# A change to a kernel

A Trainium2 kernel in raw Bass. Each change is traced through the code before it is run; then its result is given, and at the end why.

## The inputs

From the reference program:

~~~python
D_MODEL = 1024
BATCH = 1
SEQ = 1024
DEPTH = 1
DEC_BATCH = 8
DEC_SEQ = 1
PAST_LEN = 512
PAGE_SIZE = 128
N_META = 16
N_HEADS = 16
N_KV_HEADS = 4
HEAD_DIM = 64
ATTN_WIDTH = N_HEADS * HEAD_DIM
IDX_HEADS = 4
IDX_DIM = 64
TOP_K_MAX = 256
Q_BLOCK = 128
D_INNER = 2 * D_MODEL
SSD_HEAD_DIM = 64
SSD_HEADS = D_INNER // SSD_HEAD_DIM
SSD_GROUPS = 4
HEADS_PER_GROUP = SSD_HEADS // SSD_GROUPS
D_STATE = 128
CONV_W = 4
CONV_DIM = D_INNER + 2 * SSD_GROUPS * D_STATE
CHUNK = 128
D_FF = ((8 * D_MODEL // 3 + 127) // 128) * 128
EPS = 1e-6
IN_SPLITS = (ATTN_WIDTH, N_KV_HEADS * HEAD_DIM, N_KV_HEADS * HEAD_DIM, IDX_HEADS * IDX_DIM, IDX_DIM, IDX_HEADS,
             D_INNER, CONV_DIM, SSD_HEADS, D_MODEL, D_MODEL)
IN_COLS = sum(IN_SPLITS)
kernel_name = "hybrid_dsa_ssd_macaron_step"
~~~

The reference program's inputs, by name, type and shape:

~~~text
x_prompt: float32 [1, 1024, 1024]
x_sample: float32 [8, 1, 1024]
cache_k: float32 [1, 40, 128, 4, 64]
cache_v: float32 [1, 40, 128, 4, 64]
cache_kidx: float32 [1, 40, 128, 64]
state_ssm: float32 [1, 8, 32, 64, 128]
state_conv: float32 [1, 8, 3, 3072]
page_table: int32 [8, 4]
meta_tokens: float32 [16, 1024]
g_ffn1: float32 [1, 1024]
w_ffn1_gate: float32 [1, 1024, 2816]
w_ffn1_up: float32 [1, 1024, 2816]
w_ffn1_down: float32 [1, 2816, 1024]
g_mix: float32 [1, 1024]
w_in: float32 [1, 1024, 9060]
g_q: float32 [1, 64]
g_k: float32 [1, 64]
conv_w: float32 [1, 4, 3072]
conv_b: float32 [1, 3072]
dt_bias: float32 [1, 32]
a_log: float32 [1, 32]
d_skip: float32 [1, 32]
g_ssd_norm: float32 [1, 2048]
w_attn_out: float32 [1, 1024, 1024]
w_ssd_out: float32 [1, 2048, 1024]
w_o: float32 [1, 1024, 1024]
g_ffn2: float32 [1, 1024]
w_ffn2_gate: float32 [1, 1024, 2816]
w_ffn2_up: float32 [1, 1024, 2816]
w_ffn2_down: float32 [1, 2816, 1024]
~~~

## The kernel

This version passes the check below. Parts that the changes do not touch are left out, as marked.

~~~python
import functools
from contextlib import ExitStack
import concourse.bass as bass
from concourse import mybir
ALU = mybir.AluOpType
ACT = mybir.ActivationFunctionType
F32 = mybir.dt.float32
F32R = mybir.dt.float32r
BF16 = mybir.dt.bfloat16
I32 = mybir.dt.int32
U32 = mybir.dt.uint32
AX_X = mybir.AxisListType.X
P = 128
D = 1024
KD = D // P
META, SEQ, NS = 16, 1024, 8
L = META + SEQ
T = L + NS
# ... lines 19 to 21 left out
HD, NH, NKV = 64, 16, 4
TOPK = min(256, L // 4)
PAGES, PS = 4, 128
PAST = PAGES * PS
TOPK_S = min(256, (PAST + 1) // 4)
DI, DSTATE, SH, SG = 2048, 128, 32, 4
# ... lines 28 to 48 left out
class Chain:
    def __init__(self, eng, sem):
        self.eng, self.sem, self.n = eng, sem, 0
    def step(self, ins):
        ins.then_inc(self.sem, 1)
        self.n = self.n + 1
        return ins
    def run(self, ins):
        self.step(ins)
        self.settle()
    def settle(self):
        self.eng.wait_ge(self.sem, self.n)
def build(nc, A, O):
    ctx = ExitStack()
    with ctx:
        ctx.enter_context(nc.allow_non_contiguous_dma(reason="small parameter vectors"))
        def sem(name):
            return ctx.enter_context(nc.semaphore(name))
        BASE = 16512
        top = {}
        def at(name, shape, dt=F32, off=0):
            return nc.alloc_sbuf_tensor_at(name, shape, dt, offset=off)
# ... lines 71 to 73 left out
            def take(self, name, shape, dt=F32):
                n = 1
                for s in shape[1:]:
                    n *= s
                n = (n * (2 if dt == BF16 else 4) + 31) // 32 * 32
                t = at(name, shape, dt, self.cur)
                self.cur += n
                assert self.cur <= self.end, (name, self.cur - self.end)
                return t
        XB = KD * T * 4
# ... lines 84 to 86 left out
        R1 = r.cur
        X = r.take("X", [P, KD, T])
        wraw = r.take("wraw", [P, 2, 1024])
        WHI = r.cur
        whi = r.take("whi", [P, 2, 1024], F32R)
        wlo = r.take("wlo", [P, 2, 1024], F32R)
        ident = r.take("ident", [P, P])
# ... lines 94 to 96 left out
        delta8 = r.take("delta8", [P, NS, NS])
        hm = r.take("hm", [P, 2])
        rep = r.take("rep", [NS, P])
# ... lines 100 to 113 left out
        qis = r.take("qis", [P, 2, NS])
        kxs = r.take("kxs", [P, NS])
        kis = r.take("kis", [NS, 68])
        ksam = r.take("ksam", [NS, 256])
        vsam = r.take("vsam", [NS, 256])
# ... lines 119 to 122 left out
        hf = at("hf", [P, KD, T], F32, BASE + XB)
# ... lines 124 to 134 left out
        qT = at("qT", [P, KD, T], F32, R1)
# ... lines 136 to 172 left out
        SMP = a.cur
# ... lines 174 to 180 left out
        kout = at("kout", [P, NT, 256], F32, KOUT)
# ... lines 182 to 184 left out
        mb8 = a.take("mb8", [P, L], BF16)
# ... lines 186 to 188 left out
        NXB = DI // P
        xss = a.take("xss", [P, NB, NS])
        zss = a.take("zss", [P, NXB, NS])
        ys = a.take("ys", [P, NXB, NS])
# ... lines 193 to 199 stand in the diff
        k2lo = a.take("k2lo", [P, NKV, L], F32R)
        qs = a.take("qs", [P, 2, 2, KD, P], F32R)
        kgA_off = a.cur
        kgA = a.take("kgA", [P, HALFB, 256])
        kgB = at("kgB", [P, HALFB, 256], F32, R1 + XB)
        vg = at("vg", [P, NS * PAGES, 256], F32, BASE)
# ... lines 206 to 222 stand in the diff
        dt_t = at("dt_t", [SH, T], F32, SCR + T * 4)
        dl = at("dl", [SH, T], F32, SCR + 2 * T * 4)
        de = at("de", [SH, T], F32, SCR + 3 * T * 4)
        acsT = at("acsT", [SH, T], F32, SCR + 4 * T * 4)
        NCH = 1 + SEQ // P
        ttok = at("ttok", [P, NCH, TF], F32, ki2_off)
# ... lines 229 to 239 left out
        setA = ctx.enter_context(nc.psum_tensor("setA", [P, 3, 512], F32))
        setB = ctx.enter_context(nc.psum_tensor("setB", [P, 3, 512], F32))
        bankC = ctx.enter_context(nc.psum_tensor("bankC", [P, 512], F32))
        bankD = ctx.enter_context(nc.psum_tensor("bankD", [P, 512], F32))
        SETS = [setA, setB]
        CD = [bankC, bankD]
# ... lines 246 to 278 left out
        def load_tile(sp, n, half, slot, src, first=False):
# ... lines 280 to 344 left out
        for h in range(2):
            hs = slice(h * HD, (h + 1) * HD)
# ... lines 347 to 359 left out
        def act_rows(act):
# ... lines 361 to 365 left out
            for i, (dst, _, r0, n) in enumerate(ROWS):
                act.activation(dst[:, :], setB[:, 0, r0:r0 + n], ACT.Identity).then_inc(g1_loaded if i == 0 else rows_evac, 1)
            for h in range(2):
                hs = slice(h * HD, (h + 1) * HD)
# ... lines 370 to 373 left out
        def pe_rows(pe):
            pe.wait_ge(rows_loaded, 112)
            pe.transpose(setB[:, 0, 0:NROWS], vrows[:, :], ident[0:NROWS, 0:NROWS])
            pe.transpose(setB[:, 1, 0:NTAPS], trows[:, :], ident[0:NTAPS, 0:NTAPS]).then_inc(rows_T, 1)
# ... lines 378 to 393 left out
        def act_root(act, r, c):
            w = CH[c][1]
            act.wait_ge(ss_done, 3 * r + c + 1)
            act.activation(rt[:, c, 0:w], setB[:, c, 0:w], ACT.Sqrt, bias=eps[:, 0:1], scale=1.0 / D).then_inc(rt_done, 1)
# ... lines 398 to 423 left out
        def dve_scale(v, r, c, k):
            o, w = CH[c]
            ins = v.scalar_tensor_tensor(hf[:, k, o:o + w], X[:, k, o:o + w], NORMG[r][:, k:k + 1], rs[:, c, 0:w],
# ... lines 427 to 429 left out
        def dve_low(v, r, c):
            o, w = CH[c]
            for half in range(2):
                ks = slice(4 * half, 4 * half + 4)
                v.wait_ge(hr_done, 6 * r + 2 * c + half + 1)
                ins = v.tensor_tensor(hlo[:, ks, o:o + w], hf[:, ks, o:o + w], hhi[:, ks, o:o + w].bitcast(F32), ALU.subtract)
            ins.then_inc(h_ready, 1)
        def dve_norm(v, r, ch, first=0):
# ... lines 438 to 715 left out
        def pe_in(pe):
# ... lines 717 to 734 left out
            def index_scores(slot):
                for u in range(*IDX_SLOT[slot]):
                    t, h, o = IDX_UNITS[u]
                    pe.wait_ge(*((idx_relu, u - 1) if u >= 2 else (nrt_done, NU - 1 + u)))
                    hs = slice((h % 2) * HD, (h % 2) * HD + HD)
# ... lines 740 to 762 left out
        def act_in(act):
# ... lines 764 to 792 left out
            for j, (dst, k) in enumerate(HEADS):
                rows = SH if dst is dtT else P
# ... lines 795 to 812 left out
            def index_relu(slot):
                for u in range(*IDX_SLOT[slot]):
# ... lines 815 to 819 left out
                    act.activation(relu[0:qn, u % 2, 0:n], CD[u % 2][0:qn, 0:n], ACT.Relu).then_inc(idx_relu, 1)
            for j in range(2):
                for c, (o, w) in enumerate(CH):
                    act.wait_ge(gemm_done[j], 3 * (ORD_IN + 8) + c + 1)
                    act.activation(spill2[:, j, o:o + w], SETS[j][:, c, 0:w], ACT.Silu).then_inc(gemm_evac[j], 1)
# ... lines 825 to 849 left out
            def out(b):
                j = b % 2
                act.wait_ge(conv_done, b + 1)
                act.activation(cv[:, j, 0:L], cv[:, j, 0:L], ACT.Silu).then_inc(conv_silu, 1)
                act.wait_ge(conv_silu, b + 1)
                act.dma_start(xcD[b * P:(b + 1) * P, 0:L], cv[:, j, 0:L]).then_inc(slot_out[j], 16)
# ... lines 856 to 861 left out
        def spill_tile_pair(act, dst, func, q, m, i):
            for j in range(2):
                act.wait_ge(slot_out[j], m * 16)
                for c, (o, w) in enumerate(CH):
                    act.wait_ge(gemm_done[j], q * 3 + c + 1)
                    act.activation(spill[:, j, o:o + w], SETS[j][:, c, 0:w], func).then_inc(gemm_evac[j], 1)
                act.wait_ge(gemm_evac[j], q * 3 + 3)
                act.dma_start(dst[bass.ds(i * 256 + j * P, P), :], spill[:, j, :]).then_inc(slot_out[j], 16)
        def dve_in(v, ch):
            dve_norm(v, 1, ch, 1)
            dve_dt(v, ch)
            for t in range(NT + 1):
# ... lines 874 to 878 left out
                v.tensor_copy(vd, CD[t % 2][0:w, P:3 * P]).then_inc(tok_evac, 1)
# ... lines 880 to 905 left out
            for u, (t, h, o) in enumerate(IDX_UNITS):
# ... lines 907 to 911 left out
                else:
                    v.wait_ge(idx_acc, u)
                    v.scalar_tensor_tensor(dst, relu[0:qn, u % 2, 0:n], wi9[0:qn, t, h:h + 1], dst,
                                           ALU.mult, ALU.add).then_inc(idx_acc, 1)
# ... lines 916 to 947 left out
            def conv(b):
# ... lines 949 to 951 left out
                for tap in range(1, 4):
                    if tap > 1:
                        v.wait_ge(conv_step, 2 * b + tap - 1)
                    ins = v.scalar_tensor_tensor(out, xraw[:, j, 1 + tap:1 + tap + L], cw[:, b, tap:tap + 1], out,
# ... lines 956 to 968 left out
        GW = DI // SG
        HG = SH // SG
        GB = GW // P
        over = sem("phase_over")
# ... lines 973 to 980 stand in the diff
        s_done, s_masked, exp_done, o_done, o_evac, ot_done, ot_evac = (
            sem(n) for n in ("s_done", "s_masked", "exp_done", "o_done", "o_evac", "ot_done", "ot_evac"))
        pt_done = [sem("pt_doneC"), sem("pt_doneD")]
        pt_evac = [sem("pt_evacC"), sem("pt_evacD")]
        AU = [(t, pos) for t in range(NT) for pos in range(NH if t < NT - 1 else NKV)]
        UL = (NT - 1) * NH
        QP = P // 4
        tl_done, tl_evac = sem("tail_scores"), sem("tail_scores_evac")
        def query_tile(rows, t, h):
            if t < NT - 1:
                return qs[rows, t % 2, h, :, :]
            return qs[rows, t % 2, h, 0:2, :].rearrange("p c (g q) -> p (c g) q", q=QP)[:, :, 0:LAST]
# ... lines 993 to 1005 left out
        for t, _ in AU:
            DCOUNT.append(DCOUNT[-1] + sum(b for b, *_ in groups(t)))
# ... lines 1008 to 1014 stand in the diff
        a = Region(kgA_off, R1 - kgA_off)
        sconv = [a.take(f"sconv{i}", [NS * 3, HC]) for i in range(2)]
        csT = a.take("csT", [P, NB, NS * 3])
        ctmp = a.take("ctmp", [P, NB, NS])
        tailtok = [at("tailtok0", [24, HC], F32, WHI + 8192), at("tailtok1", [24, HC], F32, vtok_off)]
        a = Region(kgA_off, R1 - kgA_off)
        hs_ = a.take("hs", [P, 2, NXB, DSTATE])
        smb = a.take("smb", [P, 2, NXB, NS])
        bx = at("bx", [P, 2, NXB, DSTATE], F32, R1 + XB)
        bcb = at("bcb", [P, 2, 2 * SG * DSTATE], F32, WHI + 8192)
        hT = at("hT", [P, DI], F32, mboff)
# ... lines 1026 to 1032 left out
        h0_decayed, bx_ready, hn_ready, ys_done, ys_red, ys_ss, smp_in, ysr_ready, smp_norm = (
            sem("ssds_" + n) for n in ("decayed", "bx", "hn", "prod", "y", "ss", "in", "squares", "normed"))
        smp_act = sem("ssds_scalar_part")
        def sp_attn(sp):
# ... lines 1037 to 1045 left out
            sp.dma_start(zss[:, :, :], zD.rearrange("(b p) t -> p b t", p=P)[:, :, L:T]).then_inc(smp_loaded, 16)
# ... lines 1047 to 1076 left out
            for i in range(NS * PAGES):
                page_load(sp, kg_page(i), "cache_k", i, gathered)
            sp.wait_ge(prompt_over, 1)
            for i in range(NS * PAGES):
                page_load(sp, vg[:, i, :], "cache_v", i, v_gathered)
            sp.wait_ge(kt_evac, NT + 1)
            kp = O["k_prompt"][0, 0].rearrange("t h d -> t (h d)")
            sp.dma_start(kp[0:FULL, :].rearrange("(t p) f -> p t f", p=P), kout[:, 0:NT - 1, :]).then_inc(k_stored, 16)
            sp.dma_start(kp[FULL:L, :], kout[0:LAST, NT - 1, :]).then_inc(k_stored, 16)
            store(sp, O["k_sample"].rearrange("l b s h d -> (l b s) (h d)"), ksam[:, :])
# ... lines 1087 to 1095 stand in the diff
            page = sp.value_load(ptab[0:1, i:i + 1], min_val=0, max_val=src.shape[0] - 1)
            sp.dma_start(dst, src[bass.ds(page, 1), :, :].rearrange("a s f -> (a s) f")).then_inc(done, 16)
        def kg_page(i):
            return kgA[:, i, :] if i < HALFB else kgB[:, i - HALFB, :]
        def pool_attn(pool, ch):
            phase_over(pool, 0)
            def query_low(t):
                qn = QROWS[t]
                for h in range(2):
                    hs, other = slice(h * HD, h * HD + HD), slice((1 - h) * HD, (1 - h) * HD + HD)
                    pool.wait_ge(qs_hi, 2 * t + h + 1)
                    pool.tensor_tensor(query_tile(other, t, h), qT[hs, :, t * P:t * P + qn],
                                       query_tile(hs, t, h).bitcast(F32), ALU.subtract).then_inc(qs_ready, 1)
                    pool.wait_ge(qs_ready, 2 * t + h + 1)
            def taps():
# ... lines 1111 to 1114 left out
                for j, x_ in enumerate(srcs):
# ... lines 1116 to 1121 left out
                    pool.tensor_tensor(xss[:, :, :], xss[:, :, :], other, ALU.add).then_inc(cs_step, 1)
# ... lines 1123 to 1129 left out
            def sample_state(b):
                s = b % 2
                pool.wait_ge(h0_loaded[s], 16 * (b // 2) + 16)
                pool.tensor_tensor(hs_[:, s, :, :], hs_[:, s, :, :],
                                   smb[:, 1, :, b:b + 1].to_broadcast([P, NXB, DSTATE]), ALU.mult).then_inc(h0_decayed, 1)
# ... lines 1135 to 1137 left out
                pool.tensor_tensor(heads(bx[:, s, :, :]), by_group(0, s),
                                   smb[:, 0, :, b].rearrange("p (g k) -> p g k", g=SG).unsqueeze(3)
                                   .to_broadcast([P, SG, GB, DSTATE]), ALU.mult).then_inc(bx_ready, 1)
                pool.wait_ge(h0_decayed, b + 1)
                pool.wait_ge(bx_ready, b + 1)
                pool.tensor_tensor(hs_[:, s, :, :], hs_[:, s, :, :], bx[:, s, :, :], ALU.add).then_inc(hn_ready, 1)
# ... lines 1144 to 1151 left out
            for t in range(2, NT):
                pool.wait_ge(s_done, NH * (t - 1))
                query_low(t)
                if t == 2:
                    pool.wait_ge(tail_evac, 3)
                    pool.wait_ge(smp_act, 1)
# ... lines 1158 to 1161 left out
            dskb = dsk[:, :].unsqueeze(2).to_broadcast([P, NXB, NS])
            pool.wait_ge(ys_red, NS)
            ch.run(pool.tensor_tensor(ysr[:, :, :], xss[:, 0:NXB, :], dskb, ALU.mult))
            ch.run(pool.tensor_tensor(ys[:, :, :], ys[:, :, :], ysr[:, :, :], ALU.add))
            ch.run(pool.tensor_tensor(ys[:, :, :], ys[:, :, :], zss[:, :, :], ALU.mult))
            pool.tensor_tensor(ysr[:, :, :], ys[:, :, :], ys[:, :, :], ALU.mult).then_inc(ysr_ready, 1)
            pool.wait_ge(ysr_ready, 1)
            pool.wait_ge(prompt_over, 1)
            pool.memset(hT[:, :], 0.0).then_inc(hT_zero, 1)
# ... lines 1171 to 1176 stand in the diff
            def query(u):
                t, pos = AU[u]
                if t == NT - 1:
                    return qs[:, t % 2, pos % 2, pos // 2, :]
                return qs[:, t % 2, pos % 2, pos // 2, :]
            def tails():
                pe.wait_ge(o_evac, UL - 3)
                for g in range(NKV):
                    for k2 in (k2hi, k2lo):
                        mm = pe.matmul(setA[:, 2, g * LAST:(g + 1) * LAST], query(UL + g), k2[:, g, FULL:L],
# ... lines 1187 to 1235 left out
            def outputs(t):
                done = NH * (t + 1) + 2 if t < NT - 1 else len(AU)
                pe.wait_ge(o_evac, NH * (t + 1) if t < NT - 1 else len(AU))
# ... lines 1239 to 1260 left out
                if t and pos == 1:
                    outputs(t - 1)
            values(len(AU) - 1)
# ... lines 1264 to 1270 stand in the diff
                      start=True, stop=True).then_inc(ys_ss, 1)
            pe.wait_ge(s_rdy, 1)
            for b in range(NS + 1):
                if b < NS:
                    if b >= 2:
                        pe.wait_ge(s_idx_e, b - 1)
                    for pg in range(PAGES):
                        mm = pe.transpose(CD[b % 2][0:HD, pg * P:(pg + 1) * P], kidxg[:, b * PAGES + pg, :], ident[:, :])
                    mm.then_inc(s_idx, 1)
# ... lines 1280 to 1295 stand in the diff
                    pe.wait_ge(kt_evac, t - 1)
# ... lines 1297 to 1304 stand in the diff
            pe.wait_ge(kt_evac, NT + 1)
            pe.wait_ge(tail_evac, 5)
            pe.wait_ge(s_rdy, 2)
            for u in range(2 * NS + 1):
                if u < 2 * NS:
# ... lines 1310 to 1312 left out
                    for pg in range(PAGES):
                        mm = pe.transpose(CD[u % 2][:, pg * P:(pg + 1) * P], kg_page(b * PAGES + pg)[:, c * P:(c + 1) * P],
                                          ident[:, :])
                    mm.then_inc(s_kT, 1)
                if u >= 1:
                    b, c = (u - 1) // 2, (u - 1) % 2
                    pe.wait_ge(s_kTe, u)
                    pe.matmul(setB[:, 1, 0:1], qzz[:, u - 1, :], kT[:, c, L + b:L + b + 1], start=u == 1, stop=False)
                    pe.matmul(setB[:, 0, :], qzz[:, u - 1, :], kgT[:, b % 2, c, :], start=u == 1, stop=False)\
                        .then_inc(s_sc, 1)
# ... lines 1323 to 1344 stand in the diff
            act.wait_ge(slot_out[0], SSD_OUT0)
            act.wait_ge(slot_out[1], SSD_OUT0)
            phase_over(act, 0)
            def query_high(t):
                qn = QROWS[t]
                for h in range(2):
                    hs = slice(h * HD, h * HD + HD)
                    if t >= 2:
                        act.wait_ge(s_done, NH * (t - 1))
                    act.activation(query_tile(hs, t, h), qT[hs, :, t * P:t * P + qn], ACT.Identity).then_inc(qs_hi, 1)
# ... lines 1355 to 1365 left out
            def outputs(t):
                for half in range(2):
                    act.wait_ge(ot_done, 2 * t + half + 1)
                    if t < NT - 1:
                        act.activation(qT[:, 4 * half:4 * half + 4, t * P:(t + 1) * P],
                                       CD[half][:, :].rearrange("p (k q) -> p k q", q=P), ACT.Identity).then_inc(ot_evac, 1)
# ... lines 1372 to 1375 left out
            for u, (t, pos) in enumerate(AU):
# ... lines 1377 to 1396 left out
                if t == 0 and pos == 6:
                    act.wait_ge(smp_loaded, 80)
                    act.activation(smb[:, 1, :, :], smb[:, 1, :, :], ACT.Exp).then_inc(smp_act, 1)
                if t == 0 and pos == 12:
                    act.wait_ge(cs_step, 8)
                    act.activation(xss[:, :, :], xss[:, :, :], ACT.Silu).then_inc(tail_evac, 1)
# ... lines 1403 to 1417 stand in the diff
                dst = kout[0:w, t, :] if t < NT else ksam[:, :]
                act.activation(dst, CD[t % 2][0:w, 0:256], ACT.Identity).then_inc(kt_evac, 1)
            act.wait_ge(tail_done, 2)
            for i in range(2):
                act.activation(tailtok[i][:, :], SETS[i][0:24, :, :].rearrange("p a b -> p (a b)"), ACT.Identity)\
                    .then_inc(tail_evac, 1)
            act.wait_ge(tail_evac, 5)
            for i in range(2):
                cs_ = slice(i * HC, (i + 1) * HC)
                act.dma_start(O["conv_prompt"][0, 0][:, cs_], tailtok[i][LAST - 3:LAST, :]).then_inc(tail_saved, 16)
                act.dma_start(O["conv_sample"][0, :, 2][:, cs_], tailtok[i][LAST:24, :]).then_inc(tail_saved, 16)
            for u in range(2 * NS):
                b, c = u // 2, u % 2
                act.wait_ge(s_kT, u + 1)
                if b >= 2:
                    act.wait_ge(s_sc, 2 * (b - 2) + c + 1)
                act.activation(kgT[:, b % 2, c, :], CD[u % 2][:, :], ACT.Identity).then_inc(s_kTe, 1)
            act.wait_ge(s_sc, 2 * NS + 2)
            act.activation(ps_[:, 0:PAST + 1], ss_[:, 0:PAST + 1], ACT.Exp, bias=smn[:, 0:1], scale=-1.0,
                           accum_out=smn[:, 1:2]).then_inc(s_relu, 1)
            act.wait_ge(ys_ss, 2)
            act.activation(rss[:, :, :], rss[:, :, :], ACT.Sqrt, bias=eps[:, 0:1], scale=1.0 / GW).then_inc(smp_act, 1)
            act.wait_ge(tail_saved, 64)
            phase_over(act, 1)
        def dve_attn(v, ch):
            phase_over(v, 0)
            def mask(u):
# ... lines 1445 to 1450 left out
                if t == NT - 1:
# ... lines 1452 to 1457 left out
                    v.tensor_tensor_reduce(smx[:, s, FULL:L], stail[:, pos, :], mb8[:, FULL:L], -(HD ** -0.5), 3e38,
                                           ALU.add, ALU.min, low).then_inc(tl_evac, 1)
                    v.wait_ge(tl_evac, pos + 2)
                v.wait_ge(s_done, u + 1)
                v.tensor_tensor_reduce(smx[:, s, 0:w], SETS[s][:, :, :].rearrange("p a b -> p (a b)")[:, 0:w],
                                       bias, -(HD ** -0.5), low, ALU.add, ALU.min, nmax[:, s:s + 1]).then_inc(s_masked, 1)
# ... lines 1464 to 1483 left out
            def key_low(i):
                kv, h = i // 2, i % 2
                hs = slice(kv % 2 * HD, kv % 2 * HD + HD)
# ... lines 1487 to 1489 left out
            def sample_sum(b):
                v.wait_ge(ys_done, b + 1)
                v.tensor_reduce(ys[:, :, b], bx[:, b % 2, :, :], AX_X, ALU.add).then_inc(ys_red, 1)
# ... lines 1493 to 1498 left out
            for u, (t, pos) in enumerate(AU):
                dn = DCOUNT[u]
                for bank, b0, nb, kn in groups(t):
                    if bank == 1:
# ... lines 1503 to 1506 left out
                        v.tensor_copy(ptT[0:kn, u % 2, b0:b0 + nb, :],
                                      bankD[0:kn, 0:nb * P].rearrange("p (b q) -> p b q", q=P)).then_inc(pt_evac[1], 1)
# ... lines 1509 to 1515 left out
                    tail_mask(pos)
                if (t, pos) in SUMS:
                    sample_sum(SUMS[t, pos])
# ... lines 1519 to 1528 stand in the diff
                for c in range(2):
                    r0 = b * NH + c * 8
                    ins = v.tensor_tensor(qzz[:, 2 * b + c, r0:r0 + 8].rearrange("p (g h) -> p g h", h=2),
                                          qT[:, 4 * c:4 * c + 4, L + b:L + b + 1].to_broadcast([P, 4, 2]),
                                          hm[:, :].unsqueeze(1).to_broadcast([P, 4, 2]), ALU.mult)
            ins.then_inc(s_rdy, 1)
            v.wait_ge(ys_ss, 1)
            v.tensor_reduce(rss[:, :, :], setB[:, 2, 384:512].rearrange("p (g k b) -> p g b k", g=SG, b=NS), AX_X,
                            ALU.add).then_inc(ys_ss, 1)
            for b in range(NS):
# ... lines 1539 to 1562 stand in the diff
                v.max(t8, scs[:, 0:PAST + 1]).then_inc(topk_step, 1)
                v.wait_ge(topk_step, i * 2 + (n0 + 1))
                v.match_replace(scs[:, 0:PAST + 1], t8, scs[:, 0:PAST + 1], TAKEN).then_inc(topk_step, 1)
                v.wait_ge(topk_step, i * 2 + (n0 + 2))
            v.tensor_scalar(mss[:, 0:PAST + 1], scs[:, 0:PAST + 1], TAKEN * 0.5, MASKED, ALU.is_gt, ALU.mult)\
                .then_inc(s_top, 1)
            v.wait_ge(s_sc, 2 * NS + 1)
# ... lines 1570 to 1591 stand in the diff
        abc = [at("abc0", [P, SH, P], F32, ABC0), at("abc1", [P, SH, P], F32, BASE)]
        a = Region(AR, mboff - AR)
        y2 = a.take("y2", [P, 2, NXB, P])
        a = Region(mboff, AEND - mboff)
        a.cur += DI * 4
        zc = a.take("zc", [P, 2, NXB, P])
        es = at("es", [P, 2, HG, P], F32, WHI)
        ce = at("ce", [P, 2, HG, P], F32, WHI + 2 * HG * P * 4)
        xdt = a.take("xdt", [P, 2, GW])
# ... lines 1601 to 1640 left out
        def sp_ssd(sp):
# ... lines 1642 to 1656 left out
            def step(c, slot, used, nxt):
                o, w = tok0(c)
                sp.wait_ge(norm_ready, c * SG + SG)
                sp.dma_start(sD.rearrange("(b p) t -> p b t", p=P)[:, :, bass.ds(o, w)], y2[:, slot, :, 0:w])\
                    .then_inc(slot_out[slot], 16)
            sp.wait_ge(s_sc, 2 * NS)
# ... lines 1663 to 1666 left out
            sp.wait_ge(smp_norm, 1)
            sp.dma_start(sD.rearrange("(b p) t -> p b t", p=P)[:, :, L:T], ys[:, :, :]).then_inc(bc_stored, 16)
# ... lines 1669 to 1698 left out
        def pe_ssd(pe):
# ... lines 1700 to 1716 left out
            def step(c, slot, used, nxt):
                w = width(c)
                for g in range(SG):
                    s = g % 2
                    n = following(c, g, nxt)
                    if n is not None:
                        front(n[0], n[1], slot_of(c, g, slot), used if g < SG - 1 or slot == 0 else used + 1)
                    two = before(c, g, 2)
                    if two is not None:
                        ssq(*two)
                    wait_u(pe, m_ready, c, g, 0)
                    wait_u(pe, ce_ready, c, g, 0)
                    wait_u(pe, h_added, c, g, SG)
                    wait_u(pe, y2_ready, c, g, 2)
                    for e in range(HG):
                        m = e // 2
                        if e % 2 == 0:
# ... lines 1734 to 1742 stand in the diff
                    pe.matmul(SETS[s][:, 1, :], btok[0:w, s, :], xw[0:w, s, :], start=True, stop=True).then_inc(st_done, 1)
            pe.wait_ge(hT_zero, 2)
            front(0, 0, 0, 0)
            over_chunks(pe, step)
# ... lines 1747 to 1768 left out
        def act_ssd(act):
            def exps(c, g, slot, used):
                w, s = width(c), g % 2
                hs = slice(HG * g, HG * g + HG)
# ... lines 1773 to 1778 left out
                act.activation(ce[:, s, :, 0:w], abc[slot][:, hs, 0:w], ACT.Exp).then_inc(ce_exp, 1)
# ... lines 1780 to 1790 left out
            def ssq_copy(c, g, slot):
# ... lines 1792 to 1795 left out
                act.activation(ss4[:, slot, g, 0:w], bankD[:, 0:w], ACT.Identity).then_inc(ssq_copied, 1)
# ... lines 1797 to 1800 left out
            def step(c, slot, used, nxt):
                w = width(c)
                for g in range(SG):
                    s = g % 2
                    n = following(c, g, nxt)
                    if n is not None:
                        exps(n[0], n[1], slot_of(c, g, slot), used if g < SG - 1 or slot == 0 else used + 1)
                    two, one = before(c, g, 2), before(c, g, 1)
                    if two is not None:
                        ssq_copy(*two, slot if g >= 2 else 1 - slot)
                    if one is not None:
                        square(*one, slot if g >= 1 else 1 - slot)
                    if n is not None and nxt is None and g >= 1:
                        part_high(g - 1, 4 * NCH - 4)
            def part_high(c, ys):
                o, w = CH[c]
                act.wait_ge(y_done, ys)
                act.activation(hhi[:, :, o:o + w], qT[:, :, o:o + w], ACT.Identity).then_inc(part_hi, 1)
# ... lines 1819 to 1824 left out
        def pool_ssd(pool, ch):
            def scaled(c, g, slot):
                w, s = width(c), g % 2
                hs = slice(HG * g, HG * g + HG)
# ... lines 1829 to 1840 left out
            def step(c, slot, used, nxt):
                for g in range(SG):
                    n = following(c, g, nxt)
                    if n is not None:
                        scaled(n[0], n[1], slot_of(c, g, slot))
                    if nxt is None and g == SG - 1:
                        split_tile(pool, TILE_AO, raw_count(TILE_AO) + 3, 0, (y_done, 4 * NCH - 1))
                    hh_ = hT[:, g * GW:(g + 1) * GW].rearrange("p (e q) -> p e q", e=HG)
                    wait_u(pool, y_done, c, g, 0)
                    pool.tensor_tensor(hh_, hh_, cd[:, slot, HG * g:HG * g + HG].unsqueeze(2).to_broadcast([P, HG, HD]),
                                       ALU.mult).then_inc(hc_done, 1)
# ... lines 1852 to 1854 left out
        def dve_ssd(v, ch):
            def seg(c, g, slot, used):
# ... lines 1857 to 1862 left out
                hs = slice(HG * g, HG * g + HG)
# ... lines 1864 to 1876 left out
            def weights(c, g, slot):
# ... lines 1878 to 1880 left out
                v.tensor_tensor(es[0:w, s, :, 0:w], es[0:w, s, :, 0:w],
                                cbm[0:w, s, 0:w].unsqueeze(1).to_broadcast([w, HG, w]), ALU.mult).then_inc(m_ready, 1)
# ... lines 1883 to 1890 left out
            def state(c, g):
                wait_u(v, st_done, c, g, 0)
                wait_u(v, hc_done, c, g, 0)
                hs = slice(g * GW, (g + 1) * GW)
                v.tensor_tensor(hT[:, hs], hT[:, hs], SETS[g % 2][:, 1, :], ALU.add).then_inc(h_added, 1)
            def norm(c, slot):
# ... lines 1897 to 1899 left out
                v.reciprocal(ss4[:, slot, :, 0:w], ss4[:, slot, :, 0:w]).then_inc(rstd_ready, 1)
                v.wait_ge(rstd_ready, c + 1)
                for g in range(SG):
                    bs = slice(GB * g, GB * g + GB)
                    v.tensor_tensor(y2[:, slot, bs, 0:w], y2[:, slot, bs, 0:w],
                                    ss4[:, slot, g:g + 1, 0:w].to_broadcast([P, GB, w]), ALU.mult).then_inc(norm_ready, 1)
            def step(c, slot, used, nxt):
                for g in range(SG):
                    n = following(c, g, nxt)
                    ns = slot_of(c, g, slot)
                    if n is not None:
                        seg(n[0], n[1], ns, used if g < SG - 1 or slot == 0 else used + 1)
                    one = before(c, g, 1)
                    if one is not None:
                        gate(*one, slot if g else 1 - slot, used if g or slot == 1 else used - 1)
                        state(*one)
                    if n is not None:
                        weights(n[0], n[1], ns)
                    if g == 2 and not (isinstance(c, int) and c == 0):
                        norm(c - 1, 1 - slot)
# ... lines 1920 to 2036 left out
        def dve_part_scaled(v, s, src):
            for c, (o, w) in enumerate(CH):
                v.wait_ge(part_hi, 3 * s + c + 1)
                for k in range(KD):
                    b = KD * (s - 1) + k
                    ins = v.scalar_tensor_tensor(hlo[:, k, o:o + w], src[:, k, o:o + w], gssd[:, b:b + 1],
# ... lines 2043 to 2215 left out
def kernel(**inputs):
# ... lines 2217 to 2221 left out
    for name in _INS:
        a = np.ascontiguousarray(inputs[name])
        arrays["in_" + name] = a
        ins[name] = nc.dram_tensor("in_" + name, a.shape, mybir.dt.from_np(a.dtype), kind="ExternalInput").ap()
# ... lines 2226 to 2230 left out
~~~

## The check

Each version is built for the chip and then run in the instruction-level simulator with its race detector on. The run must end, and the outputs must be finite and agree with the reference within bounds. A version can fail by a data race, a semaphore race, a deadlock, NaN or inf, wrong values, a read of memory that it has not written, or a refusal by the build. The simulator fills memory that was never written with NaN and refuses most reads of bytes that still belong to an earlier tile.

## Change 1, to the kernel above

~~~diff
--- before.py
+++ after.py
@@ -193,7 +193,6 @@
         ysr = a.take("ysr", [P, NXB, NS])
         rss = a.take("rss", [P, SG, NS])
         assert a.cur <= AEND - 128
-        vflat = at("vflat", [1, NS, 256], F32, R1 + XB)
         HALFB = NS * PAGES // 2
         a = Region(BASE, 2 * XB)
         k2hi = a.take("k2hi", [P, NKV, L], F32R)
@@ -206,17 +205,22 @@
         a = Region(SMP, kidxg_off - SMP)
         kxT = a.take("kxT", [P, 2, PAST])
         kgT = a.take("kgT", [P, 2, 2, PAST])
-        qz = a.take("qz", [P, 2, NS, NS])
+        qz = a.take("qz", [HD, NS, 4 * NS])
         qzz = a.take("qzz", [P, 2 * NS, P])
+        PW = P - 2 * NS
+        ptZ = at("ptZ", [P, PAGES, PW + NS * P], F32, SMP)
+        assert PAGES * (PW + NS * P) * 4 <= a.cur - SMP
         SW = PAST + 8
         scs = a.take("scs", [NS, SW])
-        relus = a.take("relus", [NS, SW])
+        relus = a.take("relus", [4 * NS, SW])
         mss = a.take("mss", [NS, SW])
         ss_ = a.take("ss_", [P, SW])
         ps_ = a.take("ps_", [P, SW])
-        ptS = a.take("ptS", [P, PAGES, P])
-        pnT = a.take("pnT", [1, P])
-        dg = a.take("dg", [NS, NS])
+        osum = a.take("osum", [P, 256])
+        pown = a.take("pown", [P, NS])
+        pnZ = a.take("pnZ", [NS, P])
+        wrow = a.take("wrow", [NS, 4 * NS])
+        wcol = a.take("wcol", [4 * NS, NS])
         smn = a.take("smn", [P, 4])
         TF = 3 * SH
         dn = at("dn", [SH, T], F32, SCR)
@@ -973,8 +977,7 @@
         def phase_over(eng, i):
             eng.drain().then_inc(over, 1)
             eng.wait_ge(over, 5 * i + 5)
-        kt_done, kt_evac, gathered, vflat_loaded = (
-            sem(n) for n in ("kt_done", "kt_evac", "gathered", "vflat_loaded"))
+        kt_done, kt_evac, gathered = (sem(n) for n in ("kt_done", "kt_evac", "gathered"))
         k_stored = sem("k_stored")
         k2_hi, k2_ready, qs_hi, qs_ready = (sem(n) for n in ("k2_hi", "k2_ready", "qs_hi", "qs_ready"))
         v_gathered, prompt_over = sem("v_gathered"), sem("prompt_attn_over")
@@ -1008,7 +1011,7 @@
         s_idx, s_idx_e, s_row, s_row_e, s_pv = (sem(n) for n in ("smp_key_T", "smp_key_evac", "smp_row", "smp_row_evac", "smp_pv"))
         s_dots, s_relu, s_top, s_rdy = (sem(n) for n in ("smp_dots", "smp_relu", "smp_topk", "smp_ready"))
         s_kT, s_kTe = sem("smp_kT"), sem("smp_kT_evac")
-        s_sc, s_exp, s_pT, s_pTe = (sem(n) for n in ("smp_scores", "smp_exp", "smp_pT", "smp_pT_evac"))
+        s_sc, s_exp, s_pT, s_pTe, s_zero = (sem(n) for n in ("smp_scores", "smp_exp", "smp_pT", "smp_pT_evac", "smp_zeroed"))
         tail_done, tail_evac, tail_saved = sem("tail_done"), sem("tail_evac"), sem("tail_saved")
         st_loaded, cs_step = sem("conv_state_loaded"), sem("sample_conv_step")
         HC = CONVD // 2
@@ -1087,9 +1090,6 @@
             sp.wait_ge(v_gathered, 16 * NS * PAGES)
             sp.wait_ge(k_stored, 32)
             sp.wait_ge(tail_done, 2)
-            sp.wait_ge(s_kT, 2 * NS)
-            sp.dma_start(vflat[0:1, :, :], vsam[:, :]).then_inc(vflat_loaded, 16)
-            sp.wait_ge(vflat_loaded, 16)
         def page_load(sp, dst, cache, i, done):
             src = A[cache][0]
             src = src.rearrange("n s h d -> n s (h d)") if cache != "cache_kidx" else src
@@ -1171,6 +1171,8 @@
             pool.wait_ge(s_idx, NS)
             pool.tensor_tensor(diag[:, :, :], ident[:, :].unsqueeze(1).to_broadcast([P, NXB, P]),
                                dsk[:, :].unsqueeze(2).to_broadcast([P, NXB, P]), ALU.mult).then_inc(hT_zero, 1)
+            pool.wait_ge(s_sc, 2 * NS)
+            pool.memset(ptZ[:, :, :], 0.0).then_inc(s_zero, 1)
             phase_over(pool, 1)
         def pe_attn(pe):
             phase_over(pe, 0)
@@ -1264,7 +1266,6 @@
             outputs(NT - 1)
             pe.wait_ge(ot_evac, 2 * NT)
             pe.drain().then_inc(prompt_over, 1)
-            SC = [setA[:, 0, :], setA[:, 1, :], setB[:, 0, :], setB[:, 1, :]]
             pe.wait_ge(gathered, 16 * 2 * NS * PAGES)
             pe.wait_ge(ysr_ready, 1)
             pe.matmul(setB[:, 2, 384:512], ones[:, :], ysr[:, :, :].rearrange("p k b -> p (k b)"),
@@ -1280,16 +1281,15 @@
                 if b >= 1:
                     a_ = b - 1
                     pe.wait_ge(s_idx_e, b)
-                    for h in range(4):
-                        hs = slice((h % 2) * HD, (h % 2) * HD + HD)
-                        mm = pe.matmul(SC[h][0:NS, :], qz[hs, h // 2, a_, :], kxT[hs, a_ % 2, :],
-                                       start=a_ == 0, stop=a_ == NS - 1)
-                    mm.then_inc(s_dots, 1)
-            pe.wait_ge(ys_ss, 2)
-            for h in range(4):
-                hs = slice((h % 2) * HD, (h % 2) * HD + HD)
-                mm = pe.matmul(SETS[h % 2][0:NS, 2, h * NS:(h + 1) * NS], qis[hs, h // 2, :], kxs[hs, :], start=True, stop=True)
-            mm.then_inc(s_dots, 1)
+                    pe.matmul(setB[0:4 * NS, 0, 0:1], qz[:, a_, :], kxs[0:HD, a_:a_ + 1], start=a_ == 0, stop=a_ == NS - 1)
+                    pe.matmul(setA[0:4 * NS, 0, :], qz[:, a_, :], kxT[0:HD, a_ % 2, :],
+                              start=a_ == 0, stop=a_ == NS - 1).then_inc(s_dots, 1)
+            pe.wait_ge(s_rdy, 3)
+            pe.transpose(setA[0:4 * NS, 2, 0:NS], wrow[:, :], ident[0:NS, 0:NS]).then_inc(s_row, 1)
+            pe.wait_ge(s_relu, 2)
+            pe.wait_ge(s_row_e, 1)
+            pe.matmul(setB[0:NS, 1, 0:1], wcol[:, :], relus[:, PAST:PAST + 1], start=True, stop=True)
+            pe.matmul(setA[0:NS, 1, :], wcol[:, :], relus[:, 0:PAST], start=True, stop=True).then_inc(s_row, 1)
             for t in range(NT + 1):
                 o, w = (t * P, QROWS[t]) if t < NT else (L, NS)
                 if t >= 2:
@@ -1297,8 +1297,8 @@
                 for k in range(2):
                     mm = pe.transpose(CD[t % 2][0:w, k * P:k * P + P], kT[:, k, o:o + w], ident[:, :])
                 mm.then_inc(kt_done, 1)
-            pe.wait_ge(s_relu, 8)
-            pe.wait_ge(s_row, 4)
+            pe.wait_ge(ys_ss, 2)
+            pe.wait_ge(s_row_e, 2)
             for b in range(NB):
                 mm = pe.transpose(SETS[b // 12][0:24, b % 12 // 4, b % 4 * P:(b % 4 + 1) * P], rtail[:, b, :], ident[:, :])
             mm.then_inc(tail_done, 1)
@@ -1323,22 +1323,23 @@
             pe.wait_ge(s_top, 1)
             pe.matmul(setB[:, 0, :], rep[:, :], mss[:, 0:PAST], start=False, stop=True)
             pe.matmul(setB[:, 1, 0:1], rep[:, :], mss[:, PAST:PAST + 1], start=False, stop=True).then_inc(s_sc, 1)
-            pe.wait_ge(s_exp, 1)
+            pe.wait_ge(s_relu, 3)
             for pg in range(PAGES):
                 mm = pe.transpose(bankC[:, pg * P:(pg + 1) * P], ps_[:, pg * P:(pg + 1) * P], ident[:, :])
             mm.then_inc(s_pT, 1)
-            pe.transpose(bankD[0:1, 0:P], ps_[:, PAST:PAST + 1], ident[:, :]).then_inc(s_pT, 1)
+            pe.wait_ge(s_exp, 1)
+            pe.transpose(bankD[0:NS, 0:P], pown[:, :], ident[:, :]).then_inc(s_pT, 1)
             pe.wait_ge(s_pTe, 2)
-            pe.wait_ge(vflat_loaded, 16)
             pe.wait_ge(v_gathered, 16 * NS * PAGES)
             for b in range(NS):
-                for c in range(2):
-                    rows = slice(b * NH + c * 8, b * NH + c * 8 + 8)
-                    for pg in range(PAGES):
-                        pe.matmul(setA[:, 0, rows], vg[:, b * PAGES + pg, c * P:(c + 1) * P], ptS[:, pg, rows],
-                                  start=pg == 0, stop=False)
-                    mm = pe.matmul(setA[:, 0, rows], vflat[0:1, b, c * P:(c + 1) * P], pnT[0:1, rows],
-                                   start=False, stop=True)
+                for pg in range(PAGES):
+                    pe.matmul(setA[:, 0, 0:256], ptZ[:, pg, PW * (b + 1):PW * (b + 1) + P], vg[:, b * PAGES + pg, :],
+                              start=b == 0 and pg == 0, stop=False)
+            pe.wait_ge(s_pTe, 3)
+            pe.matmul(setA[:, 0, 0:256], pnZ[:, :], vsam[:, :], start=False, stop=True).then_inc(s_pv, 1)
+            pe.wait_ge(s_pTe, 4)
+            for c in range(2):
+                mm = pe.transpose(setA[:, 1, c * P:(c + 1) * P], osum[:, c * P:(c + 1) * P], ident[:, :])
             mm.then_inc(s_pv, 1)
             phase_over(pe, 1)
         def act_attn(act):
@@ -1403,15 +1404,9 @@
                 if pos == 4 and t < NT - 1:
                     query_high(t + 1)
             outputs(NT - 1)
-            SC = [setA[:, 0, :], setA[:, 1, :], setB[:, 0, :], setB[:, 1, :]]
-            for h in range(4):
-                act.wait_ge(s_dots, NS + 1)
-                if h:
-                    act.wait_ge(s_row_e, h)
-                    act.wait_ge(s_relu, 2 * h)
-                act.activation(relus[:, 0:PAST], SC[h][0:NS, :], ACT.Relu).then_inc(s_relu, 1)
-                act.wait_ge(s_row, h + 1)
-                act.activation(relus[:, PAST:PAST + 1], smn[0:NS, h:h + 1], ACT.Relu).then_inc(s_relu, 1)
+            act.wait_ge(s_dots, NS)
+            act.activation(relus[:, 0:PAST], setA[0:4 * NS, 0, :], ACT.Relu).then_inc(s_relu, 1)
+            act.activation(relus[:, PAST:PAST + 1], setB[0:4 * NS, 0, 0:1], ACT.Relu).then_inc(s_relu, 1)
             for t in range(NT + 1):
                 w = QROWS[t] if t < NT else NS
                 act.wait_ge(kt_done, t + 1)
@@ -1519,10 +1514,12 @@
             result(len(AU) - 1)
             v.wait_ge(o_evac, len(AU))
             v.wait_ge(ot_evac, 2 * NT)
-            for k in range(2):
-                ch.step(v.tensor_tensor(qz[:, k, :, :], delta8[:, :, :],
-                                        qis[:, k, :].unsqueeze(1).to_broadcast([P, NS, NS]), ALU.mult))
+            for h in range(4):
+                hs = slice((h % 2) * HD, (h % 2) * HD + HD)
+                ch.step(v.tensor_tensor(qz[:, :, h * NS:(h + 1) * NS], delta8[hs, :, :],
+                                        qis[hs, h // 2, :].unsqueeze(1).to_broadcast([HD, NS, NS]), ALU.mult))
             ch.step(v.memset(qzz[:, :, :], 0.0))
+            ch.step(v.tensor_scalar(kis[:, HD:68], kis[:, HD:68], (HD ** -0.5) * (4 ** -0.5), None, ALU.mult))
             ch.settle()
             v.tensor_scalar(smn[:, :], ident[:, 0:4], 0.0, None, ALU.mult).then_inc(s_rdy, 1)
             for b in range(NS):
@@ -1539,24 +1536,17 @@
                 v.wait_ge(s_idx, b + 1)
                 if b >= 2:
                     v.wait_ge(s_dots, b - 1)
-                v.tensor_copy(kxT[0:HD, b % 2, :], CD[b % 2][0:HD, :])
-                v.tensor_copy(kxT[HD:P, b % 2, :], CD[b % 2][0:HD, :]).then_inc(s_idx_e, 1)
-            v.wait_ge(s_dots, NS + 1)
-            v.wait_ge(s_rdy, 2)
-            ch.settle()
-            ch.run(v.tensor_scalar(kis[:, HD:68], kis[:, HD:68], (HD ** -0.5) * (4 ** -0.5), None, ALU.mult))
-            for h in range(4):
-                v.tensor_tensor_reduce(dg[:, :], SETS[h % 2][0:NS, 2, h * NS:(h + 1) * NS], ident[0:NS, 0:NS], 1.0, 0.0,
-                                       ALU.mult, ALU.add, smn[0:NS, h:h + 1]).then_inc(s_row, 1)
-                v.wait_ge(s_row, h + 1)
-                v.wait_ge(s_relu, 2 * h + 2)
-                if h == 0:
-                    v.tensor_scalar(scs[:, 0:PAST + 1], relus[:, 0:PAST + 1], kis[:, HD:HD + 1], None, ALU.mult)\
-                        .then_inc(s_row_e, 1)
-                else:
-                    v.scalar_tensor_tensor(scs[:, 0:PAST + 1], relus[:, 0:PAST + 1], kis[:, HD + h:HD + h + 1],
-                                           scs[:, 0:PAST + 1], ALU.mult, ALU.add).then_inc(s_row_e, 1)
-                v.wait_ge(s_row_e, h + 1)
+                v.tensor_copy(kxT[0:HD, b % 2, :], CD[b % 2][0:HD, :]).then_inc(s_idx_e, 1)
+                if b == 1:
+                    v.tensor_tensor(wrow[:, :].rearrange("p (h b) -> p h b", h=4),
+                                    ident[0:NS, 0:NS].unsqueeze(1).to_broadcast([NS, 4, NS]),
+                                    kis[:, HD:68].unsqueeze(2).to_broadcast([NS, 4, NS]), ALU.mult).then_inc(s_rdy, 1)
+            v.wait_ge(s_row, 1)
+            v.tensor_copy(wcol[:, :], setA[0:4 * NS, 2, 0:NS]).then_inc(s_row_e, 1)
+            v.wait_ge(s_row, 2)
+            v.tensor_copy(scs[:, PAST:PAST + 1], setB[0:NS, 1, 0:1])
+            v.tensor_copy(scs[:, 0:PAST], setA[0:NS, 1, :]).then_inc(s_row_e, 1)
+            v.wait_ge(s_row_e, 2)
             t8 = top8[0:NS, :]
             n0 = 2 * (TOPK // 8) * (NT - 2)
             for i in range(TOPK_S // 8):
@@ -1570,22 +1560,25 @@
             ch.step(v.tensor_scalar(ss_[:, 0:PAST], setB[:, 0, :], -(HD ** -0.5), None, ALU.mult))
             ch.run(v.tensor_scalar(ss_[:, PAST:PAST + 1], setB[:, 1, 0:1], -(HD ** -0.5), None, ALU.mult))
             v.tensor_reduce(smn[:, 0:1], ss_[:, 0:PAST + 1], AX_X, ALU.min).then_inc(s_sc, 1)
-            v.wait_ge(s_relu, 9)
+            v.wait_ge(s_relu, 3)
+            v.tensor_copy(pown[:, :], ps_[:, PAST:PAST + 1].to_broadcast([P, NS])).then_inc(s_exp, 1)
             ch.run(v.reciprocal(smn[:, 2:3], smn[:, 1:2]))
-            v.tensor_scalar(ps_[:, 0:PAST + 1], ps_[:, 0:PAST + 1], smn[:, 2:3], None, ALU.mult).then_inc(s_exp, 1)
+            v.wait_ge(s_pT, 1)
+            v.wait_ge(s_zero, 1)
+            for c in range(2):
+                v.tensor_copy(ptZ[:, 2 * c:2 * c + 2, PW:].rearrange("p g (b r) -> p g b r", r=P)[:, :, :, 0:NH],
+                              bankC[:, c * 256:(c + 1) * 256].rearrange("p (g b r) -> p g b r", g=2, r=NH)).then_inc(s_pTe, 1)
             v.wait_ge(s_pT, 2)
-            v.tensor_copy(ptS[:, :, :], bankC[:, :].rearrange("p (g r) -> p g r", r=P)).then_inc(s_pTe, 1)
-            v.tensor_copy(pnT[0:1, :], bankD[0:1, 0:P]).then_inc(s_pTe, 1)
-            v.wait_ge(smp_act, 2)
-            ch.run(v.reciprocal(rss[:, :, :], rss[:, :, :]))
-            v.tensor_tensor(ys[:, :, :].rearrange("p (g k) b -> p g k b", g=SG),
-                            ys[:, :, :].rearrange("p (g k) b -> p g k b", g=SG),
-                            rss[:, :, :].unsqueeze(2).to_broadcast([P, SG, GB, NS]), ALU.mult).then_inc(smp_norm, 1)
+            v.tensor_tensor(pnZ[:, :], bankD[0:NS, 0:P], rep[:, :], ALU.mult).then_inc(s_pTe, 1)
             v.wait_ge(s_pv, 1)
-            for hf in range(2):
-                hs = slice(hf * HD, hf * HD + HD)
-                ch.step(v.tensor_copy(qT[hs, :, L:T],
-                                      setA[hs, 0, 0:P].rearrange("p (b j h) -> p j b h", b=NS, h=2)[:, :, :, hf]))
+            v.tensor_scalar(osum[:, :], setA[:, 0, 0:256], smn[:, 2:3], None, ALU.mult).then_inc(s_pTe, 1)
+            v.wait_ge(s_pv, 2)
+            for c in range(2):
+                for hf in range(2):
+                    hs = slice(hf * HD, hf * HD + HD)
+                    ch.step(v.tensor_copy(qT[hs, 4 * c:4 * c + 4, L:T],
+                                          setA[hs, 1, c * P:(c + 1) * P]
+                                          .rearrange("p (b j h) -> p j b h", b=NS, h=2)[:, 4 * c:4 * c + 4, :, hf]))
             phase_over(v, 1)
         ABC0 = BASE + 32768
         xc = [at("xc0", [P, NB, P], F32, ABC0 + SH * P * 4), at("xc1", [P, NB, P], F32, BASE + SH * P * 4)]
@@ -1734,9 +1727,11 @@
                             pe.matmul(SETS[s][:, 0, m * P:m * P + w], diag[:, GB * g + m, :], xc[slot][:, GB * g + m, 0:w],
                                       start=True, stop=False)
                         out = SETS[s][(e % 2) * HD:(e % 2 + 1) * HD, 0, m * P:m * P + w]
-                        pe.matmul(out, xdt[0:w, s, e * HD:(e + 1) * HD], es[0:w, s, e, 0:w], start=False, stop=False)
-                        mm = pe.matmul(out, hT[:, (HG * g + e) * HD:(HG * g + e + 1) * HD], ce[:, s, e, 0:w],
-                                       start=False, stop=True)
+                        head = isinstance(c, int) and c == 0
+                        mm = pe.matmul(out, xdt[0:w, s, e * HD:(e + 1) * HD], es[0:w, s, e, 0:w], start=False, stop=head)
+                        if not head:
+                            mm = pe.matmul(out, hT[:, (HG * g + e) * HD:(HG * g + e + 1) * HD], ce[:, s, e, 0:w],
+                                           start=False, stop=True)
                     mm.then_inc(y_done, 1)
                     wait_u(pe, xw_ready, c, g, 0)
                     wait_u(pe, h_added, c, g, 2)
~~~

### Trace

1. The hunks, in order.
 - Allocations: `vflat`, `ptS`, `pnT` and `dg` go. `qz` becomes [64, 8, 32] and `relus` [32, SW]. `ptZ` is placed at SMP, and `osum`, `pown`, `pnZ`, `wrow` and `wcol` are new.
 - Semaphores: `vflat_loaded` goes and `s_zero` comes.
 - sp: the vsam-to-vflat DMA and its waits go.
 - pool: a wait on `s_sc` 16, a memset of `ptZ`, then `s_zero`.
 - PE, index scores: two matmuls per sample into setA bank 0 and setB bank 0, a transpose of `wrow` into setA bank 2, then a weighted sum into setA and setB bank 1. `ys_ss` 2 is waited on later.
 - PE, values: windows of `ptZ` against `vg`, then `pnZ` against `vsam`, then transposes of `osum`.
 - act: two Relu passes.
 - DVE: new `qz` build, early `kis` scaling, `wrow`, `wcol`, `scs`, `pown`, `ptZ`, `pnZ`, `osum` and the qT copy. The `rss` reciprocal and `ys` scaling with `smp_norm` are deleted.
 - pe_ssd: for static chunk 0 the hT matmul is skipped.

2. Space of `ptZ`. PW = 128 - 16 = 112, and a row has 112 + 1024 = 1136 words. Four pages take 18176 bytes. Below it lie kxT 4096, kgT 8192, qz 1024 and qzz 8192, which total 21504. `ptZ` fits inside those four and overlaps qzz.

3. Does the memset of `ptZ` hit live readers? The pool waits `s_sc` ≥ 16. The matmul at u = 16 brings it to 16 and is the last reader of qzz and kgT. The Trainium skill's TensorE page says matmuls complete in program order, so earlier readers have finished too. The kxT and qz readers stand earlier on that queue. Closed.

4. Windows. Sample b reads columns 112(b+1) to 112(b+1)+127, and its data stand at 112 + 128b to 112 + 128b + 15.
 - b = 0: offset 0.
 - b = 3: 496 - 448 = 48.
 - b = 7: 1008 - 896 = 112.
 
 The offset is 16b, which matches rows b*NH. The previous sample's data end at 16b - 112, at or below 0, and the next sample's start at 16b + 128. No foreign column enters.

5. `qz` and scores. Head h reads `delta8[hs]` and `qis[hs, h // 2]`, two SBUF inputs in the same quadrant, and writes partitions 0 to 63. `ch.settle()` precedes `s_rdy` 1, which the PE waits for. For each a_, the 32 columns h*8+b are nonzero only at b = a_, so accumulation over eight trips gives row h*8+b. K is 64 on both operands.

6. `kis` and `wrow`. The scaling is a `ch.step` before `ch.settle()`, and `wrow` is written at b == 1 and brings `s_rdy` to 3 after smn's 1 and qzz's 2. PE waits 3, transposes into setA bank 2, and DVE waits `s_row` 1 before writing `wcol`, then `s_row_e` 1. act brings `s_relu` to 2. The second matmul pair waits for both and gives `s_row` 2. The counts agree.

7. Do bank readers collide with the tail transposes? These go to banks 0 to 2 of both sets. setA and setB bank 0 are read by act until `s_relu` 2. setA bank 2 is read by DVE until `s_row_e` 1. Bank 1 of both is read until `s_row_e` 2. setB bank 2 is covered by `pe.wait_ge(ys_ss, 2)`. All stand before the first tail transpose.

8. CD banks in the `kt` transposes: the first two have no wait of their own, but the b = 8 trip waited `s_idx_e` 8, the last DVE read.

9. Softmax end. The exp makes `s_relu` 3, and PE then transposes `ps_` into bankC, `s_pT` 1. DVE writes `pown`, `s_exp` 1, and PE transposes it into bankD[0:8], `s_pT` 2. DVE waits `s_pT` 1 and `s_zero` 1 before two copies, so `s_pTe` is 2, then 3 with `pnZ`, then `s_pv` 1, `osum` as 4, and `s_pv` 2. PE waits 2, 3 and 4 in the same order. There is no circle. Normalisation moves to `osum` by `smn[:, 2:3]`, settled by `ch.run`.

10. setA bank 0 for the value sums was last read for `tailtok0`, and `tail_evac` 5 was waited on. The group starts once, at b = 0, pg = 0, and covers 256 columns, so no second start clears it.

11. Final copy. For half c, columns b*16 + j*2 + h are taken at j = 4c to 4c+3 and go to qT blocks 4c to 4c+3. Row 2j+hf of sample b lands as before.

12. Chunk 0 without hT. The pool zeroes hT, so its product adds zero. `stop=head` closes the group, and `mm` is the xdt matmul, so `y_done` is still incremented once per group.

13. Removed block on DVE. It read `v.wait_ge(smp_act, 2)`, `ch.run(v.reciprocal(rss...))` and the `ys` multiply `.then_inc(smp_norm, 1)`. Does another printed line take over the increment? The added DVE lines run `pown`, reciprocal of `smn`, `ptZ`, `pnZ`, `osum`, qT, then `phase_over(v, 1)`. None names `rss`, `ys` or `smp_norm`. `smp_norm` remains in the semaphore tuple and in `sp_ssd`: `sp.wait_ge(smp_norm, 1)`, followed by the DMA of `ys` to `sD` with `bc_stored`.

14. Could the act side meet it? act still does the Sqrt on `rss` and increments `smp_act` to 2, but nothing printed now waits on that 2. The passing code raised `smp_norm` once, in the deleted line. Every change stands in the diff, and unchanged left-out lines cannot contain a moved copy of that block. The semaphore therefore stays at 0.

15. Is the wait reached? `phase_over` index 1 needs five increments of `over`. The engines' waits in that phase, walked in steps 3 to 10, are satisfied, and sp loses only waits there. sp then passes `s_sc` 16 in `sp_ssd` and stops at `smp_norm` ≥ 1. Every later DMA on sp, including the ones that load or store chunks, stays unissued.

16. Weighing. The value path, the windows and the banks close. The missing `smp_norm` increment is met on every schedule. Unnormalised `ys` would be a wrong value, but its store lies behind the same wait and never leaves. The forecast is a hang in the sync queue at the start of the SSD phase.

Verdict before the run: it deadlocks (chance of passing: 3 in 100).

### Result

The version deadlocked.

~~~text
DeadlockException: Deadlock detected!
simulate(): machine quiescent with 20 timeline(s) still parked — deadlock:
  core 0 I-15028: parked on SemWait { wait: SyncWait { sync_type: semaphore, id: 221, ant_name: Some("chunk_loaded0"), wait_mode: sem_ge_imm, wait_value: Some(128), wait_reg: None }, receive_overhead_ns: 8 }
  core 0 I-1869: parked on SemWait { wait: SyncWait { sync_type: semaphore, id: 219, ant_name: Some("ssds_normed"), wait_mode: sem_ge_imm, wait_value: Some(1), wait_reg: None }, receive_overhead_ns: 0 }
  core 0 I-19270: parked on SemWait { wait: SyncWait { sync_type: semaphore, id: 221, ant_name: Some("chunk_loaded0"), wait_mode: sem_ge_imm, wait_value: Some(128), wait_reg: None }, receive_overhead_ns: 7 }
[cut]
~~~

## Trying a fix

Steps 13 to 15 found this fault. I-1869 is parked on `ssds_normed` ≥ 1, the name of `smp_norm`. I-15028 and I-19270 want 128 on `chunk_loaded0`, likely from loads queued behind it. The message is cut. The normalisation and its increment must return.

~~~diff
--- before.py
+++ after.py
@@ -1571,4 +1571,9 @@
             v.wait_ge(s_pT, 2)
             v.tensor_tensor(pnZ[:, :], bankD[0:NS, 0:P], rep[:, :], ALU.mult).then_inc(s_pTe, 1)
+            v.wait_ge(smp_act, 2)
+            ch.run(v.reciprocal(rss[:, :, :], rss[:, :, :]))
+            v.tensor_tensor(ys[:, :, :].rearrange("p (g k) b -> p g k b", g=SG),
+                            ys[:, :, :].rearrange("p (g k) b -> p g k b", g=SG),
+                            rss[:, :, :].unsqueeze(2).to_broadcast([P, SG, GB, NS]), ALU.mult).then_inc(smp_norm, 1)
             v.wait_ge(s_pv, 1)
             v.tensor_scalar(osum[:, :], setA[:, 0, 0:256], smn[:, 2:3], None, ALU.mult).then_inc(s_pTe, 1)
~~~

The block returns where DVE would otherwise wait for the value sums. The scalar engine reaches `smp_act` 2 after `s_sc` 18 and `ys_ss` 2, both supplied earlier, so no circle forms. `smp_norm` gets its one increment after the scaling of `ys`. No space or other count changes. The remaining risk is a race or a wrong value that the hang hid in the new `ptZ` path or the shortened chunk 0; the recount finds none. Chance of passing: 85 in 100.

The patched version passed the check.

The check passed, which bears out that the restored block, with its one increment of `smp_norm`, ends the hang. The patch cures the fault, because the scaling of `ys` returns with its signal, and of change 1 it takes back only the deletion of that block. Forecast: "No space or other count changes" is false, since `ch.run` also raises the chain's semaphore by one; `settle` counts it. `chunk_loaded0` rests on left-out lines, as "likely" says. The patched version was not run on a chip.

## Why change 1 failed

A wait for a count needs instructions that raise the semaphore to it; this follows from the code and the message. Before change 1 the same block, placed after the `pnT` copy on DVE, supplied the increment and scaled `ys` ahead of its store. The Trainium skill's page on debugging hangs lists an unsatisfiable semaphore wait among the causes, so a chip would hang too (not run).

The trace in hindsight. The forecast of a hang was right. Steps 13 and 14 decided it, by listing what the removed block carried and finding no other `smp_norm` increment; step 15 followed it to the sync queue.

False: step 15, "sp loses only waits there". Three lines go: two waits, and between them the DMA `sp.dma_start(vflat[0:1, :, :], vsam[:, :])`.

The patched version keeps the new value path, the windows, the bank order and the skipped hT product, and the check found no fault in them.

To carry over. When a rewrite deletes a block from one engine's stream, list each semaphore the block incremented, search every engine, the same one included, for waits on it, and see that the increments that remain still reach each count, even where the block's data has nothing to do with the part being rewritten.
